# A change to a kernel

A Trainium2 kernel in Tile for eight cores. Each change is traced through the code before it is run; then its result is given, and at the end why.

## The inputs

From the reference program:

~~~python
D_MODEL = 1024
BATCH = 1
SEQ = 2048
DEPTH = 1
DEC_BATCH = 1
DEC_SEQ = 512
PAST_LEN = 128
N_MIXERS = 4
D_FF = 4 * D_MODEL
EPS = 1e-6
POOL_WINDOWS = (2, 4, 8, 16)
N_POOL_GROUPS = len(POOL_WINDOWS)
POOL_GROUP = D_MODEL // N_POOL_GROUPS
CONV_WIDTH = 31
SGU_WIDTH = D_MODEL
SGU_HEADS = 4
SGU_HEAD_DIM = SGU_WIDTH // SGU_HEADS
SGU_CHUNK = 128
FNET_GROUPS = 4
FNET_GROUP = D_MODEL // FNET_GROUPS
N_POOL_LAYERS = (DEPTH - 0 + N_MIXERS - 1) // N_MIXERS
N_CONV_LAYERS = (DEPTH - 1 + N_MIXERS - 1) // N_MIXERS
N_SGU_LAYERS = (DEPTH - 2 + N_MIXERS - 1) // N_MIXERS
N_FNET_LAYERS = (DEPTH - 3 + N_MIXERS - 1) // N_MIXERS
kernel_name = "interleaved_pool_conv_sgu_fourier_encoder"
_drawn_inputs = setup_float32
def setup_float32(seed: int = 0) -> dict:
    key = jax.random.key(0)
    ks = jax.random.split(key, 32)
    D = D_MODEL
    def nrm(k, shape, scale):
        return jax.random.normal(k, shape, jnp.float32) * scale
    def gain(k, shape):
        return 1.0 + 0.05 * jax.random.normal(k, shape, jnp.float32)
    return {
        "x_prompt": nrm(ks[0], (BATCH, SEQ, D), 1.0),
        "x_sample": nrm(ks[1], (DEC_BATCH, DEC_SEQ, D), 1.0),
        "norm_mix_g": gain(ks[2], (DEPTH, D)),
        "norm_mlp_g": gain(ks[3], (DEPTH, D)),
        "w_up": nrm(ks[4], (DEPTH, D, D_FF), D ** -0.5),
        "w_down": nrm(ks[5], (DEPTH, D_FF, D), D_FF ** -0.5),
        "final_norm_g": gain(ks[6], (D,)),
        "pool_w": nrm(ks[7], (N_POOL_LAYERS, N_POOL_GROUPS, POOL_GROUP, POOL_GROUP), POOL_GROUP ** -0.5),
        "pool_scale": gain(ks[8], (N_POOL_LAYERS, D)),
        "conv_w_in": nrm(ks[9], (N_CONV_LAYERS, D, 2 * D), D ** -0.5),
        "conv_b_in": nrm(ks[10], (N_CONV_LAYERS, 2 * D), 0.02),
        "conv_dw": nrm(ks[11], (N_CONV_LAYERS, CONV_WIDTH, D), CONV_WIDTH ** -0.5),
        "conv_dw_b": nrm(ks[12], (N_CONV_LAYERS, D), 0.02),
        "conv_ln_g": gain(ks[13], (N_CONV_LAYERS, D)),
        "conv_ln_b": nrm(ks[14], (N_CONV_LAYERS, D), 0.02),
        "conv_w_out": nrm(ks[15], (N_CONV_LAYERS, D, D), D ** -0.5),
        "conv_b_out": nrm(ks[16], (N_CONV_LAYERS, D), 0.02),
        "sgu_w_in": nrm(ks[17], (N_SGU_LAYERS, D, 2 * SGU_WIDTH), D ** -0.5),
        "sgu_b_in": nrm(ks[18], (N_SGU_LAYERS, 2 * SGU_WIDTH), 0.02),
        "sgu_ln_g": gain(ks[19], (N_SGU_LAYERS, SGU_WIDTH)),
        "sgu_ln_b": nrm(ks[20], (N_SGU_LAYERS, SGU_WIDTH), 0.02),
        "sgu_ws": nrm(ks[21], (N_SGU_LAYERS, SGU_HEADS, SGU_CHUNK, SGU_CHUNK), SGU_CHUNK ** -0.5),
        "sgu_bs": gain(ks[22], (N_SGU_LAYERS, SGU_HEADS, SGU_CHUNK)),
        "sgu_w_out": nrm(ks[23], (N_SGU_LAYERS, SGU_WIDTH, D), SGU_WIDTH ** -0.5),
        "sgu_b_out": nrm(ks[24], (N_SGU_LAYERS, D), 0.02),
        "fnet_w_out": nrm(ks[25], (N_FNET_LAYERS, D, D), D ** -0.5),
        "fnet_b_out": nrm(ks[26], (N_FNET_LAYERS, D), 0.02),
    }
def setup_float32(seed=0):
    import zlib
    import numpy as np
    out = dict(_drawn_inputs(seed))
    spreads = {}
    factors = {}
    for name, (base, spread) in spreads.items():
        noise = np.random.default_rng([zlib.crc32(name.encode()), seed]).standard_normal(out[name].shape)
        drawn = base * np.exp(spread * noise) if base else spread * noise
        out[name] = __import__('jax').numpy.asarray(drawn.astype(out[name].dtype))
    for name, factor in factors.items():
        out[name] = (out[name] * factor).astype(out[name].dtype)
    return out
def setup_inputs():
    return {k: jnp.asarray(v).astype(jnp.bfloat16) for k, v in setup_float32(0).items()}
~~~

## The kernel

This version passes the check below.

~~~python
from contextlib import ExitStack
import ml_dtypes
import numpy as np
import concourse.bass as bass
from concourse import mybir
from concourse.libnrt import PhysicalAddress, get_dma_mask_from_physical, physical_to_logical_core_id
D = 1024
F = 4096
S_P = 2048
S_S = 512
NP_ = 256
NS_ = 64
NT = NP_ + NS_
WINS = (2, 4, 8, 16)
EPS = 1e-6
KT = D // 128
FT = F // 128
DS = D // 2 + 1
ROWS = (128, 128, 112)
REACH = (((0, 136, 0),), ((120, 256, 0),), ((0, 8, 0), (248, 320, 8)))
WID = (136, 136, 80)
PITCH = (144, 144, 80)
BOFF = (0, 4 * PITCH[0], 4 * (PITCH[0] + PITCH[1]))
NBAND = 4 * sum(PITCH)
TOEP = 144
NSTAT = 4 * TOEP
NEND = 4 * WID[2] + NS_
def input_shard_spec():
    return {}
def _rank0_of(arm):
    first = arm.logical - arm.logical % 8
    for k in range(128):
        if physical_to_logical_core_id(k, arm.node_id_4) == first:
            return PhysicalAddress.from_phys(k, node_id=arm.node_id_4)
    raise AssertionError(first)
def _inside(g, t, lo, hi, win):
    a, b = np.maximum(t - win // 2, lo), np.minimum(t + win // 2, hi)
    return (g >= a) & (g < b), b - a
def _table():
    r, t = np.arange(128)[:, None], np.arange(TOEP)[None] - 8
    stat = [_inside(r, t, -999, 999, win)[0] / win - (r == t) for win in WINS]
    ends = np.zeros((8, ROWS[2], NEND), np.float32)
    for pid in range(8):
        own = 256 * pid
        rows_s = min(max(64 * pid - 8, 0), S_S - 80) + np.arange(80)[:, None]
        rows_p = np.concatenate([max(own - 8, 0) + np.arange(16), min(own + 248, S_P - 16) + np.arange(16)])[:, None]
        cols_s = 64 * pid + np.arange(64)[None]
        cols_p = own + np.concatenate([np.arange(8), 248 + np.arange(8)])[None]
        mine = (rows_p >= own) & (rows_p < own + 256)
        for w, win in enumerate(WINS):
            o = w * WID[2]
            full, cnt = _inside(rows_s, cols_s, 0, S_S, win)
            ends[pid, :80, o + 16:o + 80] = full / cnt - (rows_s == cols_s)
            full, cnt = _inside(rows_p, cols_p, 0, S_P, win)
            ends[pid, 80:, o:o + 16] = full / cnt - mine * _inside(rows_p, cols_p, -9999, 9999, win)[0] / win
        ends[pid, :80, 4 * WID[2]:] = rows_s == cols_s
    return np.concatenate(stat, 1).astype(ml_dtypes.bfloat16), ends.astype(ml_dtypes.bfloat16)
def kernel(tc, ins, outs):
    nc = tc.nc
    bf, f32 = mybir.dt.bfloat16, mybir.dt.float32
    AF, OP = mybir.ActivationFunctionType, mybir.AluOpType
    ENG = mybir.EngineType
    ts = bass.ts
    stat_np, ends_np = _table()
    stat_t = nc.inline_tensor(stat_np, name="band_table")
    ends_t = nc.inline_tensor(ends_np, name="ends_table")
    x_p, x_s = ins["x_prompt"][0], ins["x_sample"][0]
    w_up = ins["w_up"][0].rearrange("(k p) f -> p k f", p=128)
    w_dn = ins["w_down"][0].rearrange("(k p) d -> p k d", p=128)
    pool_w = ins["pool_w"][0].rearrange("g (c p) e -> p (g c) e", p=128)
    out_p, out_s = outs[0][0], outs[1][0]
    with ExitStack() as st:
        E = st.enter_context
        c = E(tc.sbuf_pool(name="c", bufs=1))
        wup_pool = E(tc.sbuf_pool(name="wup", bufs=5))
        wk = E(tc.sbuf_pool(name="wk", bufs=3))
        ps = E(tc.psum_pool(name="ps", bufs=8))
        pro = tc.sbuf_pool(name="pro", bufs=1)
        pr = pro.__enter__()
        def bank():
            return ps.tile([128, 512], f32, name="mm")
        pw = pr.tile([128, 8, 256], bf, name="pw")
        gv = pr.tile([24, 128], bf, name="gv")
        scb = pr.tile([128, D], bf, name="scb")
        xt = [pr.tile([128, D], bf, name=f"xt{r}") for r in range(3)]
        stat = c.tile([128, NSTAT], bf, name="stat")
        ends = pr.tile([ROWS[2], NEND], bf, name="ends")
        ident = c.tile([128, 128], bf, name="ident")
        nc.gpsimd.memset(ident[:], 0.0)
        nc.gpsimd.affine_select(out=ident[:], in_=ident[:], compare_op=OP.not_equal, fill=1.0, base=0, pattern=[[-1, 128]], channel_multiplier=1)
        ident = ident[:]
        for i, n in enumerate(("norm_mix_g", "norm_mlp_g")):
            nc.gpsimd.dma_start(out=gv[8 * i:8 * i + 8], in_=ins[n][0].rearrange("(k p) -> k p", p=128))
        nc.gpsimd.dma_start(out=gv[16:24], in_=ins["final_norm_g"].rearrange("(k p) -> k p", p=128))
        for arm in tc.SwitchCoreId([ENG.SP]):
            rank = arm.logical % 8
            own, s0 = 256 * rank, min(max(64 * rank - 8, 0), S_S - 80)
            before, after = max(own - 8, 0), min(own + 248, S_P - 16)
            nc.sync.dma_start(out=xt[0][:], in_=x_p[own:own + 128, :])
            nc.sync.dma_start(out=xt[1][:], in_=x_p[own + 128:own + 256, :])
            nc.sync.dma_start(out=xt[2][0:80], in_=x_s[s0:s0 + 80, :])
            nc.sync.dma_start(out=xt[2][80:96], in_=x_p[before:before + 16, :])
            nc.sync.dma_start(out=xt[2][96:112], in_=x_p[after:after + 16, :])
            nc.sync.dma_start(out=scb[0:32, 0:512], in_=ins["pool_scale"][0:1, 0:512].to_broadcast([32, 512]))
            nc.sync.dma_start(out=stat[:], in_=stat_t[:, :])
            nc.sync.dma_start(out=ends[:], in_=ends_t[rank])
        nc.sync.dma_start(out=pw[:, 0:4], in_=pool_w[:, 0:4])
        nc.sync.dma_start(out=scb[:, 512:D], in_=ins["pool_scale"][0:1, 512:D].to_broadcast([128, 512]))
        nc.sync.dma_start(out=pw[:, 4:8], in_=pool_w[:, 4:8])
        wub = []
        wdn = c.tile([128, FT, D], bf, name="wdn")
        def load_up(b):
            t = wup_pool.tile([128, KT, 512], bf, name="wub")
            for h in range(2 if b < 3 else 1):
                ks = slice(4 * h, 4 * h + 4) if b < 3 else slice(0, KT)
                nc.sync.dma_start(out=t[:, ks], in_=w_up[:, ks, ts(b, 512)])
            wub.append(t)
        for b in range(FT // 4):
            load_up(b)
        for h in range(2):
            for b in range(4):
                nc.sync.dma_start(out=wdn[:, ts(b, 8), ts(h, 512)], in_=w_dn[:, ts(b, 8), ts(h, 512)])
        g3b = c.tile([128, D], bf, name="g3b")
        nc.sync.dma_start(out=g3b[:], in_=ins["final_norm_g"].rearrange("(o d) -> o d", o=1).to_broadcast([128, D]))
        warm = c.tile([128, 512], bf, name="warm")
        nc.vector.memset(warm[:], 1.0)
        ones = warm[:, 0:128]
        epst = c.tile([128, 1], f32, name="epst")
        nc.vector.memset(epst[:], EPS)
        ssq = pr.tile([128, 6], f32, name="ssq")
        nc.vector.memset(ssq[:], 1.0)
        rest = pr.tile([128, 3], f32, name="rest")
        rms = pr.tile([128, 4], f32, name="rms")
        nc.scalar.activation(out=rms[:, 3:4], in_=epst[:], func=AF.Sqrt)
        gcol = c.tile([128, 24], f32, name="gcol")
        pws = pr.tile([128, 8, 256], bf, name="pws")
        diag = c.tile([128, KT, 128], bf, name="diag")
        junk = pr.tile([128, D], bf, name="junk")
        junk2 = [pr.tile([128, 640], bf, name=f"junk2_{r}") for r in range(3)]
        s1 = pr.tile([128, 3], f32, name="s1")
        band = pr.tile([128, NBAND], bf, name="band")
        dT = pr.tile([128, KT, NT], bf, name="dT")
        sq2 = pr.tile([128, KT, NT], bf, name="sq2")
        pad = [c.tile([128, 128], bf, name=f"pad{i}") for i in range(4)]
        x2g = c.tile([128, KT, NT], bf, name="x2g")
        x2r = c.tile([128, KT, NT], bf, name="x2r")
        a2T = c.tile([128, FT, NT], bf, name="a2T")
        xtok = [c.tile([128, KT, 128], bf, name=f"xtok{i}") for i in range(2)]
        s2b = c.tile([128, NT], f32, name="s2b")
        rms2 = c.tile([128, NT], f32, name="rms2")
        def dve_square(r, part, a, b):
            nc.vector.scalar_tensor_tensor(out=junk2[r][0:ROWS[r], 0:b - a], in0=xt[r][0:ROWS[r], a:b], scalar=1.0,
                                           in1=xt[r][0:ROWS[r], a:b], op0=OP.mult, op1=OP.mult,
                                           accum_out=ssq[0:ROWS[r], part:part + 1])
        def act_square(r, part, a, b):
            nc.scalar.activation(out=junk[0:ROWS[r], a:b], in_=xt[r][0:ROWS[r], a:b], func=AF.Square,
                                 accum_out=ssq[0:ROWS[r], part:part + 1])
        def invert(r):
            nc.vector.reciprocal(s1[0:ROWS[r], r:r + 1], rms[0:ROWS[r], r:r + 1])
        def scale_band(r, w0, w1):
            n = ROWS[r]
            to = band[0:n, BOFF[r] + w0 * PITCH[r]:BOFF[r] + w1 * PITCH[r]]
            if r < 2:
                to = to.rearrange("p (w c) -> p w c", w=w1 - w0)[:, :, 0:WID[r]]
                fr = stat[:, w0 * TOEP:w1 * TOEP].rearrange("p (w c) -> p w c", w=w1 - w0)[:, :, 8 - 8 * r:8 - 8 * r + WID[r]]
            else:
                fr = ends[:, w0 * WID[2]:w1 * WID[2]]
            nc.vector.tensor_scalar(out=to, in0=fr, scalar1=s1[0:n, r:r + 1], scalar2=None, op0=OP.mult)
        with tc.manual_schedule(engines={ENG.PE, ENG.DVE, ENG.Activation, ENG.Pool}):
            wp = bank()
            def spin(n):
                for i in range(n):
                    nc.tensor.matmul(wp[:], lhsT=ones, rhs=warm[:], start=True, stop=True)
            for p in range(32, 128, 32):
                nc.gpsimd.tensor_copy(scb[p:p + 32, 0:512], scb[0:32, 0:512])
            def scale_pool(eng, a, n, half=None):
                cols = slice(0, 256) if half is None else ts(half, 128)
                eng.tensor_tensor(
                    out=pws[:, a:a + n, cols].rearrange("p (g c) e -> p g c e", c=2),
                    in0=pw[:, a:a + n, cols].rearrange("p (g c) e -> p g c e", c=2),
                    in1=scb[:, 128 * a:128 * (a + n)].rearrange("p (g c e) -> p g c e", g=n // 2, c=1)[:, :, :, cols].to_broadcast([128, n // 2, 2, 256 if half is None else 128]),
                    op=OP.mult)
            px, pd = {}, {}
            def place(e, homes=None, rs=(0, 1, 2)):
                if e not in px:
                    px[e] = [(0, NT, home[e] if e < 2 else bank(), 0)] if homes is None else [(0, 192, homes[0], 320), (192, NT, homes[1], 320)]
                for r in rs:
                    a, b = ((0, 128), (128, 256), (256, 320))[r]
                    for lo, hi, t, at in px[e]:
                        l, h = max(lo, a), min(hi, b)
                        if l >= h:
                            continue
                        rhs = ident[:, l - a:h - a] if r < 2 else ends[0:80, 4 * WID[2]:]
                        n = ROWS[r] if r < 2 else 80
                        nc.tensor.matmul(t[:, at + l - lo:at + h - lo], lhsT=xt[r][0:n, ts(e, 128)], rhs=rhs,
                                         start=(l == lo and e != 4), stop=False, skip_group_check=True)
            pd[5] = wp
            for k in range(2, 5):
                pd[k] = bank()
            home = [bank(), bank()]
            early = ((0, None), (1, None), (2, (pd[2], pd[3])), (3, (pd[4], pd[5])), (4, home))
            pd[0], pd[1] = bank(), bank()
            spin(6)
            for r in range(2):
                if r:
                    spin(1)
                for e, homes in early:
                    place(e, homes, (r,))
            def root(r):
                n = ROWS[r]
                nc.scalar.activation(out=rms[0:n, r:r + 1], in_=ssq[0:n, 2 * r:2 * r + 1], func=AF.Sqrt, scale=1.0 / D, bias=rest[0:n, r:r + 1])
            def share(r):
                n = ROWS[r]
                nc.vector.tensor_scalar(out=rest[0:n, r:r + 1], in0=ssq[0:n, 2 * r + 1:2 * r + 2], scalar1=1.0 / D, scalar2=EPS, op0=OP.mult, op1=OP.add)
            act_square(0, 0, 0, 512)
            dve_square(0, 1, 512, D)
            share(0)
            act_square(1, 2, 0, 448)
            dve_square(1, 3, 448, D)
            root(0)
            act_square(2, 4, 0, 608)
            dve_square(2, 5, 608, D)
            share(1)
            share(2)
            gps = pd[0][:, NT:NT + 24]
            nc.tensor.matmul(gps, lhsT=gv[:], rhs=ident[0:24, 0:24], start=True, stop=True, skip_group_check=True)
            for e, homes in early:
                place(e, homes, (2,))
            root(1)
            root(2)
            nc.scalar.activation(out=gcol[:], in_=gps, func=AF.Copy)
            invert(0)
            scale_band(0, 0, 4)
            invert(1)
            invert(2)
            scale_band(1, 0, 1)
            scale_band(2, 0, 4)
            scale_band(1, 1, 4)
            scale_pool(nc.vector, 0, 2, 0)
            scale_pool(nc.gpsimd, 0, 2, 1)
            for h in range(2):
                scale_pool(nc.gpsimd, 2, 2, h)
            for g in range(2, 4):
                scale_pool(nc.gpsimd, 2 * g, 2)
            def pooled(k, r):
                for i, (a, b, o) in enumerate(REACH[r]):
                    o += BOFF[r] + (k // 2) * PITCH[r]
                    nc.tensor.matmul(pd[k][:, a:b], lhsT=xt[r][0:ROWS[r], ts(k, 128)], rhs=band[0:ROWS[r], o:o + b - a],
                                     start=(r == 0 and k not in (2, 3, 4, 5)), stop=(r == 2 and i == 1), skip_group_check=True)
            def drain_pooled(k):
                if k % 2:
                    nc.scalar.activation(out=dT[:, k], in_=pd[k][:, 0:NT], func=AF.Copy, scale=gcol[:, k:k + 1])
                else:
                    nc.vector.tensor_scalar(out=dT[:, k], in0=pd[k][:, 0:NT], scalar1=gcol[:, k:k + 1], scalar2=None, op0=OP.mult)
            def fold(b, a):
                nc.vector.tensor_tensor(out=sq2[:, a], in0=sq2[:, a], in1=sq2[:, b], op=OP.add)
            def mix(e):
                g = e // 2
                for cc in range(2):
                    for lo, hi, t, at in px[e]:
                        nc.tensor.matmul(t[:, at:at + hi - lo], lhsT=pws[:, 2 * g + cc, ts(e % 2, 128)], rhs=dT[:, 2 * g + cc, lo:hi],
                                         start=False, stop=(cc == 1), skip_group_check=True)
            def settle(e):
                for lo, hi, t, at in px[e]:
                    nc.scalar.activation(out=x2r[:, e, lo:hi], in_=t[:, at:at + hi - lo], func=AF.Copy)
                nc.vector.tensor_scalar(out=x2g[:, e], in0=x2r[:, e], scalar1=gcol[:, 8 + e:9 + e], scalar2=None, op0=OP.mult)
                if e % 2 or e == 6:
                    nc.vector.tensor_tensor(out=sq2[:, e], in0=x2r[:, e], in1=x2r[:, e], op=OP.mult)
                else:
                    nc.gpsimd.tensor_tensor(out=sq2[:, e], in0=x2r[:, e], in1=x2r[:, e], op=OP.mult)
            for k in range(6):
                pooled(k, 0)
            for ks in ((0, 1), (2, 3, 4, 5)):
                for r in (1, 2):
                    for k in ks:
                        pooled(k, r)
                        if r == 2:
                            drain_pooled(k)
            zz = []
            def up_k(ft, k):
                b = wub[ft // 4]
                nc.tensor.matmul(zz[ft][:, 0:NT], lhsT=b[:, k, ts(ft % 4, 128)], rhs=x2g[:, k], start=(k == 0), stop=(k == KT - 1))
            def more_pooled(k):
                pd[k] = bank()
                for r in range(3):
                    pooled(k, r)
                drain_pooled(k)
            mix(0)
            mix(1)
            more_pooled(6)
            settle(0)
            settle(1)
            mix(2)
            settle(2)
            more_pooled(7)
            mix(3)
            settle(3)
            zz.append(bank())
            zz.append(bank())
            for k in range(KT):
                for ft in range(2):
                    up_k(ft, k)
                for e in {1: (4,), 2: (5,), 3: (6, 7)}.get(k, ()):
                    if e > 4:
                        place(e)
                    mix(e)
                    settle(e)
            for j in range(4, KT):
                nc.gpsimd.tensor_scalar(out=diag[:, j], in0=ident, scalar1=gcol[:, 16 + j:17 + j], scalar2=None, op0=OP.mult)
            for t in pad:
                nc.gpsimd.memset(t[:], 0.0)
            def up_evac(ft):
                t = wk.tile([128, NT], bf, name="relu")
                nc.vector.scalar_tensor_tensor(out=t[:], in0=zz[ft][:, 0:NT], scalar=0.0, in1=s2b[:], op0=OP.max, op1=OP.mult)
                nc.scalar.activation(out=a2T[:, ft], in_=t[:], func=AF.Square)
            def up(ft):
                zz.append(bank())
                for k in range(KT):
                    up_k(ft, k)
            fold(7, 6)
            fold(5, 4)
            fold(6, 4)
            fold(3, 2)
            fold(1, 0)
            fold(2, 0)
            fold(4, 0)
            up(2)
            up(3)
            q = bank()
            nc.tensor.matmul(q[:, 0:NT], lhsT=ones, rhs=sq2[:, 0], start=True, stop=True)
            nc.scalar.activation(out=rms2[:], in_=q[:, 0:NT], func=AF.Sqrt, scale=1.0 / D, bias=epst[:])
            nc.vector.reciprocal(s2b[:], rms2[:])
            for ft in range(4):
                up_evac(ft)
            blocks = [(ci, bd, bt) for ci in range(2) for bd in range(4) for bt in range(4)]
            for ft in range(4, FT):
                up(ft)
                up_evac(ft)
                for ci, bd, bt in blocks[32 * (ft - 4) // (FT - 4):32 * (ft - 3) // (FT - 4)]:
                    t0 = 128 * ci + 32 * bt
                    nc.vector.transpose(out=xtok[ci][32 * bt:32 * bt + 32, :, 32 * bd:32 * bd + 32],
                                        in_=x2r[32 * bd:32 * bd + 32, :, t0:t0 + 32])
            pro.__exit__(None, None, None)
            rvp = E(tc.sbuf_pool(name="rvp", bufs=1, reuse_waits="tile"))
            near = [rvp.tile([128, 3, D], bf, name=f"near{i}") for i in range(2)]
            far = [rvp.tile([128, 4, D], bf, name=f"far{i}") for i in range(2)]
            near.append(rvp.tile([128, 2, DS], f32, name="near2"))
            far.append(rvp.tile([128, 2, DS], f32, name="far2"))
            os_near = rvp.tile([128, 2, D], bf, name="os_near")
            os_far = rvp.tile([128, 2, D], bf, name="os_far")
            ysend = rvp.tile([64, DS], f32, name="ysend")
            ysend_y = ysend[:].bitcast(bf)
            nc.gpsimd.memset(near[2][:], 0.0)
            nc.gpsimd.memset(far[2][:], 0.0)
            shared = [t[:] for t in near + far]
            cc = E(tc.collective(replica_groups=[list(range(8))], shared_outs=shared, sems=7))
            GROUPS = (((1, 2, 3, 4, 5, 6, 7),), ((1, 2), (3, 4, 5), (6, 7)), ((1, 2), (3, 4, 5), (6, 7)))
            FIRST = (0, 1, 4)
            def slot(ci, r):
                if ci < 2:
                    return near[ci][:, r - 1] if r < 4 else far[ci][:, r - 4]
                if r < 4:
                    return near[2][64:128, 0] if r == 3 else near[2][64 * (r - 1):64 * r, 1]
                return far[2][64 * (r % 2):64 * (r % 2) + 64, (r - 4) // 2]
            def send(ci, src, a, b, first=False, last=False):
                for arm in tc.SwitchCoreId([ENG.Pool]):
                    rank = arm.logical % 8
                    if rank == 0:
                        if first:
                            cc.wait_entry_barrier(synchronizes=shared)
                        if last:
                            for g, ranks in enumerate(GROUPS[ci]):
                                cc.wait_inc(cc.sems[FIRST[ci] + g], (3 if ci == 2 else 1) * sum(16 if r < 4 else 8 for r in ranks),
                                            acquire=[near[0][:], far[0][:]] if ci == 0 else [slot(ci, r) for r in ranks])
                        continue
                    to = _rank0_of(arm)
                    dst = slot(ci, rank)[:, a:b]
                    sem = cc.sems[FIRST[ci] + [g for g, ranks in enumerate(GROUPS[ci]) if rank in ranks][0]]
                    cc.remote_dma(dst, src[:, a:b], remote_sem=sem, pid=to.pnc, routing_id=to.rid,
                                  dma_engine_mask=get_dma_mask_from_physical(arm.pa.phys, to.phys))
            def store(*pairs):
                for arm in tc.SwitchCoreId([ENG.SP]):
                    if arm.logical % 8 == 0:
                        for to, fr in pairs:
                            nc.sync.dma_start(out=to, in_=fr)
            def gather(ci, yo):
                send(ci, yo, 0, D, first=(ci == 0), last=True)
                dst = out_p.rearrange("(r c p) d -> c p r d", c=2, p=128)[ci]
                if ci == 0:
                    store((dst[:, 0], yo[:]), (dst[:, 1:4], near[0][:]), (dst[:, 4:8], far[0][:]))
                else:
                    store((dst[:, 0], yo[:]), (dst[:, 1:3], near[1][:, 0:2]), (dst[:, 3], near[1][:, 2]),
                          (dst[:, 4:6], far[1][:, 0:2]), (dst[:, 6:8], far[1][:, 2:4]))
            def down(j, c0, n, mid):
                m = bank()
                fuse = c0 == 256 and j == KT - 1
                if fuse:
                    nc.tensor.matmul(m[:, 0:n], lhsT=ident, rhs=x2r[:, j, c0:c0 + n], start=True, stop=False)
                for f in range(FT):
                    nc.tensor.matmul(m[:, 0:n], lhsT=wdn[:, f, ts(j, 128)], rhs=a2T[:, f, c0:c0 + n],
                                     start=(f == 0 and not fuse), stop=(f == FT - 1))
                    if f == 20 and mid:
                        mid()
                u = wk.tile([128, 128], bf, name="u") if n == 128 else pad[j % 2]
                sq = pad[2] if fuse else wk.tile([128, 128], bf, name="sq")
                if fuse:
                    nc.scalar.activation(out=sq[:, 0:n], in_=m[:, 0:n], func=AF.Square)
                    nc.scalar.activation(out=u[:, 0:n], in_=m[:, 0:n], func=AF.Copy)
                else:
                    nc.vector.tensor_tensor(out=u[:, 0:n], in0=m[:, 0:n], in1=x2r[:, j, c0:c0 + n], op=OP.add)
                    nc.scalar.activation(out=sq[:, 0:n], in_=u[:, 0:n], func=AF.Square)
                return u, sq
            def add_up(j, sq, acc):
                if j == 0:
                    nc.gpsimd.tensor_copy(acc[0][:, 0:64], sq[:, 0:64])
                elif j < KT - 1:
                    nc.gpsimd.tensor_tensor(out=acc[j == KT - 2][:, 0:64], in0=acc[0][:, 0:64], in1=sq[:, 0:64], op=OP.add)
            def to_rows(j, ug, bds):
                to = ysend_y[:, 0:D].rearrange("p (k d) -> p k d", d=128)
                for bd in bds:
                    for bt in range(2):
                        nc.vector.transpose(out=to[32 * bt:32 * bt + 32, j - 1:j + 1, 32 * bd:32 * bd + 32],
                                            in_=ug[32 * bd:32 * bd + 32, :, 32 * bt:32 * bt + 32])
            def post(j, u, sq, y, ss, acc):
                if j == KT - 1:
                    nc.tensor.matmul(ss[:, 0:1], lhsT=acc[1][:], rhs=ones[:, 0:1], start=True, stop=False)
                    nc.tensor.matmul(ss[:, 0:1], lhsT=sq[:], rhs=ones[:, 0:1], start=False, stop=True)
                nc.tensor.matmul(y[:, ts(j - 4, 128)], lhsT=u[:], rhs=diag[:, j], start=True, stop=True)
            def root3(n, ss):
                r3 = wk.tile([128, 1], f32, name="r3")
                nc.scalar.activation(out=r3[0:n], in_=ss[0:n, 0:1], func=AF.Sqrt, scale=1.0 / D, bias=epst[0:n])
                return r3
            z = c.tile([128, D], bf, name="z")
            zg = c.tile([128, D], bf, name="zg")
            def down_rows(ci):
                yo = c.tile([128, D], bf, name=f"yo{ci}")
                ss = wk.tile([128, 4], f32, name="ss")
                xr = xtok[ci][:].rearrange("p k d -> p (k d)")
                for h in range(2):
                    m = bank()
                    hs = ts(h, 512)
                    for f in range(FT):
                        nc.tensor.matmul(m[:], lhsT=a2T[:, f, ts(ci, 128)], rhs=wdn[:, f, hs], start=(f == 0), stop=(f == FT - 1))
                    nc.vector.tensor_tensor(out=z[:, hs], in0=m[:], in1=xr[:, hs], op=OP.add)
                    nc.scalar.activation(out=yo[:, hs], in_=z[:, hs], func=AF.Square, accum_out=ss[:, h:h + 1])
                    eng = nc.vector if h else nc.gpsimd
                    eng.tensor_tensor(out=zg[:, hs], in0=z[:, hs], in1=g3b[:, hs], op=OP.mult)
                    if h == 0:
                        nc.vector.tensor_scalar(out=ss[:, 2:3], in0=ss[:, 0:1], scalar1=1.0 / D, scalar2=EPS, op0=OP.mult, op1=OP.add)
                r3 = wk.tile([128, 1], f32, name="r3")
                nc.scalar.activation(out=r3[:], in_=ss[:, 1:2], func=AF.Sqrt, scale=1.0 / D, bias=ss[:, 2:3])
                def rest():
                    s3 = wk.tile([128, 1], f32, name="s3")
                    nc.vector.reciprocal(s3[:], r3[:])
                    nc.scalar.activation(out=yo[:, 0:512], in_=zg[:, 0:512], func=AF.Copy, scale=s3[:])
                    nc.vector.tensor_scalar(out=yo[:, 512:1024], in0=zg[:, 512:1024], scalar1=s3[:], scalar2=None, op0=OP.mult)
                    gather(ci, yo)
                return rest
            def scale_rows(eng, to, fr, h=None):
                s3 = fr[:, D // 2:DS]
                fr = fr.bitcast(bf)[:, 0:D] if h is None else fr.bitcast(bf)[:, ts(h, 512)]
                if eng is nc.scalar:
                    eng.activation(out=to, in_=fr, func=AF.Copy, scale=s3)
                else:
                    eng.tensor_scalar(out=to, in0=fr, scalar1=s3, scalar2=None, op0=OP.mult)
            def sample_post(j, y, ss):
                if j == 5:
                    nc.scalar.activation(out=ysend_y[:, 512:768], in_=y[0:64, 0:256], func=AF.Copy)
                elif j == 6:
                    nc.scalar.activation(out=ysend_y[:, 768:896], in_=y[0:64, 256:384], func=AF.Copy)
                    send(2, ysend, 256, 448)
                elif j == 7:
                    r3 = root3(64, ss)
                    nc.vector.tensor_copy(ysend_y[:, 896:D], y[0:64, 384:512])
                    nc.vector.reciprocal(ysend[:, D // 2:DS], r3[0:64])
                    send(2, ysend, 448, DS, last=True)
                    dst = out_s.rearrange("(s q) d -> q s d", q=128)
                    scale_rows(nc.vector, os_near[0:64, 0], ysend[:])
                    for h in range(2):
                        scale_rows(nc.vector, os_near[:, 1, ts(h, 512)], near[2][:, 1], h)
                    scale_rows(nc.scalar, os_near[64:128, 0], near[2][64:128, 0])
                    for h in range(2):
                        scale_rows(nc.vector, os_far[:, h], far[2][:, h])
                    store((out_s[0:64], os_near[0:64, 0]), (out_s[64:192, 0:512], os_near[:, 1, 0:512]),
                          (out_s[64:192, 512:D], os_near[:, 1, 512:D]), (dst[:, 2], os_far[:, 0]),
                          (out_s[192:256], os_near[64:128, 0]), (dst[:, 3], os_far[:, 1]))
            down_rows(0)()
            later = [down_rows(1)]
            pend = None
            y = bank()
            ss = bank()
            acc = (wk.tile([128, 128], f32, name="acc"), pad[3])
            ug = ready = None
            for j in range(KT):
                u, sq = down(j, 256, 64, pend)
                pend = None
                while later:
                    later.pop()()
                add_up(j, sq, acc)
                if ready:
                    to_rows(*ready)
                    ready = None
                    if j == 4:
                        send(2, ysend, 0, 256)
                if j < 4:
                    if j % 2 == 0:
                        ug = wk.tile([128, 2, 64], bf, name="ug")
                    nc.scalar.activation(out=ug[:, j % 2], in_=u[:, 0:64], func=AF.Copy, scale=gcol[:, 16 + j:17 + j])
                    if j % 2:
                        ready = (j, ug, range(4))
                    continue
                def pend(a=(j, u, sq, y, ss, acc)):
                    post(*a)
                    sample_post(a[0], y, ss)
            pend()
~~~

## The check

Each version is built for the chip and then run in the instruction-level simulator with its race detector on. The run must end, and the outputs must be finite and agree with the reference within bounds. A version can fail by a data race, a semaphore race, a deadlock, NaN or inf, wrong values, a read of memory that it has not written, or a refusal by the build. The simulator fills memory that was never written with NaN and refuses most reads of bytes that still belong to an earlier tile. Tile gives a tile its slot at its first write; tiles of one tag take their slots in the order in which the code first writes them, while other ready work may be reordered; a deadlock over slots is found when the kernel is built. The race detector takes semaphore waits and drains, with what follows from them, as order. Queue order serves between TensorE's matmuls and transposes, except in the row-tile case below; on another engine it does not order a compute instruction's write after an earlier compute instruction's read, whatever the distance. It also counts as data races, when nothing orders them, two engines on one PSUM bank and 32-partition quadrant, reads included; two matmuls from different row tiles of one tiling mode into one bank and quadrant; and two Pool instructions in which different Q7 cores both read or both write the same 16 partitions, the cores being counted from each operand's start partition. A wait on an engine's compute instruction covers its earlier compute instructions. Most reads of SBUF or PSUM bytes last written under another tensor's name are refused, padding included.

## Change 1, to the kernel above

~~~diff
--- before.py
+++ after.py
@@ -370,7 +370,7 @@
                             cc.wait_entry_barrier(synchronizes=shared)
                         if last:
                             for g, ranks in enumerate(GROUPS[ci]):
-                                cc.wait_inc(cc.sems[FIRST[ci] + g], (3 if ci == 2 else 1) * sum(16 if r < 4 else 8 for r in ranks),
+                                cc.wait_inc(cc.sems[FIRST[ci] + g], (2 if ci == 2 else 1) * sum(16 if r < 4 else 8 for r in ranks),
                                             acquire=[near[0][:], far[0][:]] if ci == 0 else [slot(ci, r) for r in ranks])
                         continue
                     to = _rank0_of(arm)
@@ -468,12 +468,11 @@
                     nc.scalar.activation(out=ysend_y[:, 512:768], in_=y[0:64, 0:256], func=AF.Copy)
                 elif j == 6:
                     nc.scalar.activation(out=ysend_y[:, 768:896], in_=y[0:64, 256:384], func=AF.Copy)
-                    send(2, ysend, 256, 448)
                 elif j == 7:
                     r3 = root3(64, ss)
                     nc.vector.tensor_copy(ysend_y[:, 896:D], y[0:64, 384:512])
                     nc.vector.reciprocal(ysend[:, D // 2:DS], r3[0:64])
-                    send(2, ysend, 448, DS, last=True)
+                    send(2, ysend, 256, DS, last=True)
                     dst = out_s.rearrange("(s q) d -> q s d", q=128)
                     scale_rows(nc.vector, os_near[0:64, 0], ysend[:])
                     for h in range(2):
~~~

### Trace

1. Hunks in order.
- Hunk 1: in `send`, the expected value of `cc.wait_inc` for `ci == 2` uses factor 2 instead of 3. It touches `cc.sems[4]`, `[5]` and `[6]` on rank 0.
- Hunk 2a: at `j == 6`, `send(2, ysend, 256, 448)` is removed; the ACT copy into `ysend_y[:, 768:896]` stays.
- Hunk 2b: at `j == 7`, the last send covers f32 columns 256 to `DS` = 513 instead of 448 to 513. It touches `ysend`, `near[2]` and `far[2]`.

2. Semaphore arithmetic. `FIRST[2]` is 4, and the groups are (1,2), (3,4,5), (6,7), giving sems 4, 5 and 6. One send adds 16 for rank < 4 and 8 otherwise.
- The sends with `ci == 2` are now `send(2, ysend, 0, 256)` at `j == 4` and `send(2, ysend, 256, DS, last=True)` at `j == 7`, so two per rank.
- Sem 4 receives 2·(16+16) = 64, and the wait is 2·32 = 64.
- Sem 5 receives 2·(16+8+8) = 64, and the wait is 64.
- Sem 6 receives 2·(8+8) = 32, and the wait is 32.
No wait exceeds what arrives, so rank 0 does not hang on count.

3. Can a wait be met early, by a mix of increments? The Trainium skill on DMA warns that intermediate counts do not show which bytes landed when transfers share a semaphore. Here each wait equals the total of every increment its semaphore ever gets from these sends, so it is met only after both sends of every rank in its group have completed. Partial mixing cannot satisfy it.

4. Does the increment per send depend on its width? The 16 or 8 is the same for the old widths 256, 192 and 65 f32, and for the `ci` 0 sends of 1024 bf16. The mask comes from `get_dma_mask_from_physical(arm.pa.phys, to.phys)`, with no size in it. The new row is 257·4 = 1028 bytes, between the 260-byte and 2048-byte rows already sent; 64 partitions stay outermost. The counts per send are unaffected.

5. Coverage of the destination. `dst = slot(ci, rank)[:, a:b]` and `src[:, a:b]` are both [64, 257]; columns 0..255 and 256..512 tile all 513 without gap or overlap. The slots of `near[2]` and `far[2]` are `DS` wide, so 513 is in bounds.

6. Are all source bytes written before the last send? In bf16 columns, `ysend_y` 0..511 comes from `to_rows` for pairs (0,1) and (2,3). Columns 512..767 come from ACT at `j == 5`, 768..895 from ACT at `j == 6`, 896..1023 from `tensor_copy` on DVE at `j == 7`. The f32 column 512 comes from `nc.vector.reciprocal(ysend[:, D // 2:DS], r3[0:64])`. So f32 256..512 is complete under the name `ysend`, and the writes precede the send in program order.

7. What waits left with the removed send? It held Pool's wait on the ACT copies of `j` = 5 and 6. The last send now reads those bytes itself, so Tile's access tracking gives it a wait on ACT as well as on DVE. Is any other Pool work relying on the removed one? `add_up(6)` is traced before the old send's place, and `add_up(7)` falls through both branches. The next Pool item is the last send itself, whose dependencies are its own.

8. Write-after-read on `ysend`: the send at `j == 4` reads f32 0..255 only; later writes start at f32 256. With the middle send gone, no remote read of 256..447 is in flight when DVE writes 448 and above. No new overlap arises.

9. Rank 0 takes the `last` arm as before, acquiring `slot(ci, r)` for ranks 1 to 7. Its `scale_rows` calls on `near[2]` and `far[2]` follow that acquire. The partitions read in `os_near[:, 1]` are ranks 1 and 2, in `os_near[64:128, 0]` rank 3, and in `os_far` ranks 4 to 7; all have both sends in. On other ranks, the memset zeros are finite and are not stored.

10. Cyclic waiting: nothing before the last send waits for an arrival count of `ci == 2`, and senders continue past it without waiting for rank 0. `j == 7` needs `ss` and `y` from `post`, which use `acc[1]` from `add_up(6)`, already issued on Pool. No cycle is visible, and no tile or slot is added.

11. Weighing: the riskiest new access is the read of `ysend` 256..512 by one send across two writing engines; tracked writes at `j` = 5, 6 and 7 close it, and `(2 if ci == 2 else 1)` matches two sends. The values sent are the same as before, only later. The forecast is a pass.

Verdict before the run: it passes the check (chance of passing: 95 in 100).

### Result

The version passed the check.

## Why change 1 passed

A near version deadlocked:

~~~text
concourse.bass_interp.DeadlockException: Deadlock detected!
 Core 0 deadlocked waiting for Sem96 (barrier_Pool_Activation_PE_DVE_SP_gather), sem=1 is_ge 4 in instruction I-24782
 Core 0 deadlocked waiting for Sem106 (collective_5_88), sem=64 is_ge 96 in instruction I-34348
~~~

From that version to this one:

~~~diff
--- before.py
+++ after.py
@@ -371,5 +371,5 @@
                         if last:
                             for g, ranks in enumerate(GROUPS[ci]):
-                                cc.wait_inc(cc.sems[FIRST[ci] + g], (3 if ci == 2 else 1) * sum(16 if r < 4 else 8 for r in ranks),
+                                cc.wait_inc(cc.sems[FIRST[ci] + g], (2 if ci == 2 else 1) * sum(16 if r < 4 else 8 for r in ranks),
                                             acquire=[near[0][:], far[0][:]] if ci == 0 else [slot(ci, r) for r in ranks])
                         continue
~~~

The change could most easily break in its counts. Two sends per rank remain for `ci == 2`: `send(2, ysend, 0, 256)` and `send(2, ysend, 256, DS, last=True)`. At 16 for ranks below 4 and 8 otherwise, the three groups receive 2·32 = 64, 2·32 = 64 and 2·16 = 32. The line that keeps it right is `(2 if ci == 2 else 1) * sum(16 if r < 4 else 8 for r in ranks)`.

The near version differs only in having 3 there. It then expects 96, 96 and 48, and its message reports `Sem106 (collective_5_88), sem=64 is_ge 96`: both sends arrived and a third was still awaited. Groups (1, 2) and (3, 4, 5) both fit 64 of 96; the message does not say outright which it is.

The rule is a settled fact of the tools. `cc.wait_inc`, called as in this kernel, executes nothing itself: later accesses of the `acquire` buffers wait for the count, and so does the kernel's end. So I-34348 is likely a reader of `near[2]` or `far[2]`, or the end wait. The other stuck line is a barrier.

Each new count is also the whole total, so no partial mix meets it. The two column ranges cover 0 to 513, and bf16 columns 512 to 1023 and the reciprocal are written before the last send.

On a chip. No chip run of this version is shown, and a pass in the simulator leaves that open.

The trace in hindsight. Step 2 decided it: 64, 64 and 32 are both received and awaited, and the near version's stop at 64 against 96 confirms two sends at 32 for the group it reports; the other two counts rest on the same arithmetic and on the pass. Step 3 added that each wait is the full total, which rules out an early pass. 

Step 4 rested on an unprinted helper, `get_dma_mask_from_physical`, for the claim that the width does not alter the increment. The near version's 64, reached with a 257-column send, and the pass settle that. Step 7 relied on Tile's tracking to replace the wait that the removed send carried; the pass, with the race detector on, supports it in the simulator.

To carry over. When remote sends that share a semaphore are merged or split, recount for every group the sends per rank times their increments against the announced total, then check that the column ranges still tile the buffer and that the source is written before the merged send.
